# A change to a kernel

A Trainium2 kernel in raw Bass. Each change is traced through the code before it is run; then its result is given, and at the end why.

## The inputs

From the reference program:

~~~python
D_MODEL = 1024
BATCH = 1
SEQ = 256
DEPTH = 2
GRID_W = 64
CTX_LEN = 256
N_MIXERS = 2
EXPAND = 2
E_HY = EXPAND * D_MODEL
FILTER_EMB = 33
FILTER_WIDTH = 64
DECAY_TARGET = 1e-2
FAST_DECAY_PCT = 0.3
SLOW_DECAY_PCT = 1.5
MAX_DECAY = math.log(DECAY_TARGET) / FAST_DECAY_PCT
MIN_DECAY = math.log(DECAY_TARGET) / SLOW_DECAY_PCT
HEAD_DIM = 128
N_HEADS = (EXPAND * D_MODEL) // HEAD_DIM
N_KV = N_HEADS // 4
GROUP = N_HEADS // N_KV
QD = N_HEADS * HEAD_DIM
KVD = N_KV * HEAD_DIM
ROPE_AXIS_DIM = HEAD_DIM // 2
ROPE_THETA = 10000.0
Q_BLOCK = 128
EPS = 1e-6
W_LRU = D_MODEL // 2
LRU_BLOCKS = 8
LRU_C = 8.0
CONV_K = 4
SSM_HEAD_DIM = 64
SSM_D_INNER = D_MODEL
SSM_HEADS = SSM_D_INNER // SSM_HEAD_DIM
SSM_GROUPS = 2
SSM_STATE = 128
SSM_CHUNK = 128
SSM_CONV_CH = SSM_D_INNER + 2 * SSM_GROUPS * SSM_STATE
ATTN_HEAD_DIM = 64
ATTN_Q_HEADS = (D_MODEL // 2) // ATTN_HEAD_DIM
ATTN_KV_HEADS = 2
WINDOW = 128
ATTN_BLOCK = WINDOW
IN_COLS = sum(_SEG)
PEER_HEADS = 8
def setup_inputs(seed=0):
    out = dict(first_inputs(seed))
    for name, value in second_inputs(seed + 1).items():
        if name != "x":
            out[name + "_2"] = value
    return out
def setup_inputs(seed=0):
    import zlib
    import numpy as np
    out = dict(_drawn_inputs(seed))
    spreads = {}
    factors = {'hy_conv_b': 3.066,
     'hy_fb1': 6.618,
     'hy_fb2': 5.535,
     'hy_fb3': 4.985,
     'hy_freq': 4.307,
     'at_q_g': 7.492,
     'at_k_g': 8.0,
     'rg_conv_b_2': 3.534,
     'rg_ba_2': 64.0,
     'rg_bx_2': 47.316,
     'ssm_conv_b_2': 4.157,
     'ssm_d_2': 6.722,
     'ssm_norm_g_2': 5.216,
     'attn_sinks_2': 8.0}
    for name, (base, spread) in spreads.items():
        noise = np.random.default_rng([zlib.crc32(name.encode()), seed]).standard_normal(out[name].shape)
        drawn = base * np.exp(spread * noise) if base else spread * noise
        out[name] = __import__('jax').numpy.asarray(drawn.astype(out[name].dtype))
    for name, factor in factors.items():
        out[name] = (out[name] * factor).astype(out[name].dtype)
    return out
~~~

## The kernel

This version passes the check below. Parts that the changes do not touch are left out, as marked.

~~~python
from contextlib import ExitStack
import numpy as np
import concourse.bass as bass
from concourse import mybir
ALU = mybir.AluOpType
ACT = mybir.ActivationFunctionType
AX_X = mybir.AxisListType.X
F32 = mybir.dt.float32
F32R = mybir.dt.float32r
U32 = mybir.dt.uint32
P = 128
D = 1024
T = 256
T2 = 2 * T
KT = D // P
DEPTH = 2
CHUNK = 2048
UNITS = 4
UNIT = CHUNK // UNITS
RING = 4
E_HY = 2 * D
ADA_EARLY, ADA_LATE = 8, 16
CT = E_HY // P
HEADS, KV_HEADS = 16, 4
# ... lines 25 to 34 left out
CONST = [("ident", P), ("ones", P), ("iota", P), ("causal", P), ("eps6", 1), ("eps5", 1), ("sel", 2)]
HYC = [("re", 2 * T), ("im", 2 * T), ("sn", 2 * T), ("rex", 2 * P), ("ire", 2 * T), ("iim", 2 * T),
       ("z", T)]
ROPE = [("cos", T), ("sin", T), ("rot", P)]
# ... lines 39 to 44 left out
def columns(table):
    at, out = 0, {}
    for name, n in table:
        out[name] = (at, n)
        at += n
    return out, at
class Uses:
    def __init__(self, n):
        self.n, self.base = n, 0
    def at(self, off, i=0, per=0):
        k = self.base + off
        return k % self.n, (k // self.n + i * (per // self.n) if per else k // self.n)
def program(nc, A, out):
    ctx = ExitStack()
    with ctx:
# ... lines 60 to 65 left out
        def table(name, layout):
            at, n = columns(layout)
            t = sb(name, [P, n])
            return t, {k: t[:, a:a + m] for k, (a, m) in at.items()}
# ... lines 70 to 77 left out
        ident, ones, iota = C["ident"], C["ones"], C["iota"]
        RES, VEC = 2 * KT * T, columns(VEC1)[1]
        ARENA = 38160
# ... lines 81 to 84 left out
        arena = nc.alloc_sbuf_tensor_at("arena", [P, ARENA], F32, offset=base + 4 * RES)
        def arena_r(name, at, words):
            return nc.alloc_sbuf_tensor_at(name, [P, words], F32R, offset=base + 4 * (RES + at))
        vec_t = arena[:, ARENA - VEC:]
        V1 = {k: vec_t[:, a:a + m] for k, (a, m) in columns(VEC1)[0].items()}
        class Carve:
            def __init__(self, at=0, mem=arena):
                self.at, self.mem = at, mem
            def take(self, *shape):
                n = int(np.prod(shape))
                ap = self.mem[:, self.at:self.at + n]
                self.at += n
                assert self.at <= ARENA, self.at
# ... lines 98 to 106 left out
        bank = [ctx.enter_context(nc.psum_tensor(f"bank{b}", [P, 512], F32)) for b in range(8)]
        H1_R = view(arena_r("h1_r", 0, 2 * KT * T2)[:, :], 2 * KT)
        H1_HI, H1_LO = H1_R[:, 0:KT, :], H1_R[:, KT:, :]
        c1 = Carve(2 * KT * T2)
        YG_AT = c1.at
# ... lines 112 to 124 left out
        PR4_AT = c1.at
# ... lines 126 to 132 left out
        end1 = c1.at
        ADAROW = arena[:, YG_AT:YG_AT + ADA_EARLY * 256].rearrange("p (n c) -> p n c", n=ADA_EARLY)
        HF = Carve(YG_AT + 2 * 3072).take(4, T)
        keep = BLOCKS * T + 2 * UNITS * UNIT
        KEEP1 = arena[:, keep:keep + P]
        SILC = arena[:, keep + P:keep + 3 * P].rearrange("p (k s) -> p k s", s=32)
        LROW = arena[:, keep + 3 * P:keep + 5 * P]
# ... lines 140 to 142 left out
        SQ1 = arena[:, 0:KT * T2].rearrange("p (k t) -> p k t", k=KT)
# ... lines 144 to 147 left out
        KR = c2.take(KV_HEADS, T2)
        VR = c2.take(KV_HEADS, T2)
        QR = c2.take(HEADS, T)
        ZG = c2.take(HEADS, T)
        SQA = c2.take(512)
        RSA = c2.take(512)
        QN = c2.take(512)
        RT1 = c2.take(512)
        RT2 = c2.take(512)
        QF = c2.take(512)
        VS = c2.take(4, P)
        PRB = c2.take(4, 512)
        PTR = c2.take(4, 512)
        STAT = c2.take(4, 4)
        rope_at, rope_n = columns(ROPE)
        rope_t = c2.take(rope_n)
        RO = {k: rope_t[:, a:a + m] for k, (a, m) in rope_at.items()}
        assert max(c2.at, end1) <= BLOCKS * T, (c2.at, end1)
        OG = arena[:, 0:HEADS * T].rearrange("p (h t) -> p h t", h=HEADS)
        og_r = H1_R.rearrange("p a t -> p (a t)")
        OG_LO, OG_HI = view(og_r[:, 0:HEADS * T], HEADS), view(og_r[:, HEADS * T:2 * HEADS * T], HEADS)
        c3 = Carve()
        SQ = c3.take(KT, T)
        MU = c3.take(T)
        RS = c3.take(T)
        PRJ_AT = c3.at
        PRJ = c3.take(34, T)
        MIX_AT = c3.at
        MIX = c3.take(16, T)
        RG_AT = c3.at
# ... lines 178 to 192 left out
        end3 = c3.at
# ... lines 194 to 203 left out
        G = arena[:, 0:BLOCKS * T].rearrange("p (j t) -> p j t", j=BLOCKS)
        c5 = Carve(0, arena_r("peer_r", BLOCKS * T, 2 * UNITS * UNIT + 4 * T))
        SPLIT = c5.take(UNITS, 2, UNIT)
        GPR = c5.take(2, 2, T)
        GA = Carve(BLOCKS * T + c5.at).take(T)
        c5 = Carve(BLOCKS * T)
        OHA = c5.take(8, P)
        OHB = c5.take(8, P)
        PAIR = c5.take(3, T)
# ... lines 213 to 220 left out
        WK_AT = c6.at
# ... lines 222 to 231 left out
        assert c6.at <= MAIN * T, c6.at
# ... lines 233 to 251 left out
        split_lo = sem("split_lo")
        unit_used = sem("unit_used")
        wide_in = sem("wide_in")
        part_hi = sem("part_hi")
        part_lo = sem("part_lo")
        bank_free = sems("bank_free", 2)
# ... lines 258 to 273 left out
        B = [Uses(1), Uses(1)]
        stored = sem("stored")
        def wide(ap, axis, n):
            shape = list(ap.shape)
            shape.insert(axis, n)
# ... lines 279 to 285 stand in the diff
                       (f"peer{l}", MAIN, 1), (f"post{l}", EARLY // 2, 0)]
        first, uses, at, used = {}, {}, 0, [0, 0]
# ... lines 288 to 294 stand in the diff
            full, rest = divmod(n, RING)
            if full > 1:
                with e.Fori(0, full) as i:
                    for j in range(RING):
                        yield i, j
            else:
                for j in range(full * RING):
                    yield 0, j
            for j in range(rest):
                yield full, j
        def slot_of(name, i, j):
# ... lines 306 to 311 stand in the diff
            s, r = slot_of(name, i, j)
            pe.wait_ge(w_landed[s], 16 * (r + 1))
            return wring[:, s, :]
        def wait_done(e, name, i, j):
            s, r = slot_of(name, i, j)
# ... lines 317 to 330 left out
        SPLIT_PHASES = [(name, n) for name, n, _ in PHASES if name != "ada" and name[:3] != "pre"]
        split_first, at = {}, 0
        for name, n in SPLIT_PHASES:
            split_first[name] = at
            at += n * UNITS
        def unit_of(name, i, q):
            return split_first[name] + UNITS * RING * i + q
        def raw_quarter(name, i, j, q):
            return wring[:, slot_of(name, i, j)[0], q * UNIT:(q + 1) * UNIT]
        def hi_quarter(act, name, i, j, q, n, buf):
            s, r = slot_of(name, i, j)
            act.wait_ge(w_landed[s], 16 * (r + 1))
            act.wait_ge(unit_used, n + 1)
            act.activation(SPLIT[:, buf, 0, :], raw_quarter(name, i, j, q), ACT.Copy).then_inc(split_hi, 1)
        def lo_quarter(v, name, i, j, q, n, buf, last):
            v.wait_ge(split_hi, n + 1)
            v.tensor_tensor(SPLIT[:, buf, 1, :], raw_quarter(name, i, j, q), SPLIT[:, buf, 0, :].bitcast(F32),
                            ALU.subtract).then_inc(split_lo, 1)
# ... lines 349 to 358 left out
        def mm3(pe, out_ap, w_hi, w_lo, x_hi, x_lo, start, stop, **kw):
            pe.matmul(out_ap, w_hi, x_hi, start=start, stop=False, **kw)
            pe.matmul(out_ap, w_hi, x_lo, start=False, stop=False, **kw)
            return pe.matmul(out_ap, w_lo, x_hi, start=False, stop=stop, **kw)
        piece = lambda ap, q: ap[:, 4 * q:4 * q + 4, :]
        def parts_scalar(act, src, hi):
            for q in range(UNITS):
                act.activation(piece(hi, q), piece(src, q), ACT.Copy).then_inc(part_hi, 1)
        def parts_vector(v, src, hi, lo, base):
# ... lines 368 to 388 stand in the diff
                work(0, 0)
            if full > 1:
                with e.Fori(0, full - 1) as i:
                    for j in range(RING):
                        work(i, j + 1)
                        drain(i, j)
            lead = (full - 1) if full > 1 else 0
            for j in range(n - RING * lead):
                if RING * lead + j + 1 < n:
                    work(lead, j + 1)
                drain(lead, j)
        def hi_chunk(act, name):
            def work(i, j):
                for q in range(UNITS):
                    hi_quarter(act, name, i, j, q, unit_of(name, i, UNITS * j + q), q)
            return work
        def hi_rest(act, name):
            work = hi_chunk(act, name)
            for j in range(1, 8):
                work(0, j)
        def lo_chunk(v, name):
            def work(i, j):
                for q in range(UNITS):
                    lo_quarter(v, name, i, j, q, unit_of(name, i, UNITS * j + q), q, q == UNITS - 1)
            return work
        def wait_product(e, name, i, j):
            e.wait_ge(unit_used, unit_of(name, i, UNITS * j + UNITS - 1) + 1 + UNITS)
        def ada_scalar(act):
            act.wait_ge(vec_in, 16)
            act.wait_ge(silc_ready, 1)
            act.activation(SILC[:, :, 0:2], V1["c"].rearrange("p (k s) -> p k s", s=2), ACT.Silu).then_inc(silc_ready, 1)
        def ada_rows_of(pe, ap, w):
            for k in range(KT):
                q = slice(32 * (k % 4), 32 * (k % 4) + 32)
# ... lines 423 to 428 left out
        def ada_tensor(pe):
# ... lines 430 to 434 left out
            for j in range(ADA_EARLY):
                w = wait_chunk(pe, "ada", j // RING, j % RING)
                b, u = bank_of("ada", j // RING, j % RING)
                pe.wait_ge(bank_free[b], u + 1)
                ada_rows_of(pe, bank[b], lambda k: w[:, k * 256:(k + 1) * 256]).then_inc(
                    chunk_done[slot_of("ada", j // RING, j % RING)[0]], 1)
                if j:
                    turn(j - 1)
            turn(ADA_EARLY - 1)
        def ada_bias(v, ap, src, at, n):
            return v.tensor_tensor(ap.rearrange("p (n s) -> p n s", s=2), src.rearrange("p (n s) -> p n s", s=2),
                                   wide(V1["ada_b"][:, at:at + n], 2, 2), ALU.add)
        def ada_scale(v, l):
            v.scalar_tensor_tensor(adag[:, l], adac[:, l, 8:16], 1.0, wide(V1["norm_g"][:, 8 * l:8 * l + 8], 2, 2),
                                   ALU.add, ALU.mult)
        def ada_vector(v):
            for j in range(ADA_EARLY):
                b, _ = bank_of("ada", j // RING, j % RING)
                wait_done(v, "ada", j // RING, j % RING)
                v.tensor_copy(ADAROW[:, j, :], bank[b][:, 0:256]).then_inc(bank_free[b], 1)
                v.drain().then_inc(ada_rows, 1)
            sums_vector(v, 0)
            v.wait_ge(ada_cols, ADA_EARLY)
            ada_bias(v, KEEP1[:, 0:4 * ADA_EARLY], bank[2][:, 0:4 * ADA_EARLY], 0, 2 * ADA_EARLY)
# ... lines 459 to 471 left out
        def rms_scalar(act, l):
# ... lines 473 to 478 left out
            act.activation(H1_HI[:, :, T:T2], TM1[:, :, T:T2], ACT.Copy).then_inc(h_ready, 1)
# ... lines 480 to 484 left out
        def sums_vector(v, l):
# ... lines 486 to 488 left out
            v.tensor_tensor(TM1, X, wide(RS1, 1, KT), ALU.mult).then_inc(rs_ready, 1)
        def rms_vector(v, l):
# ... lines 491 to 495 left out
            v.tensor_copy(H1_HI[:, :, 0:T], TM1[:, :, 0:T])
            v.drain()
            v.tensor_tensor(H1_LO[:, :, 0:T], TM1[:, :, 0:T], H1_HI[:, :, 0:T].bitcast(F32), ALU.subtract)
            v.wait_ge(h_ready, 2 * l + 1)
            v.tensor_tensor(H1_LO[:, :, T:T2], TM1[:, :, T:T2], H1_HI[:, :, T:T2].bitcast(F32),
# ... lines 501 to 573 left out
        def tile_product3(pe, name, i, j, t, width):
            pe.wait_ge(bank_free[t], uses[name][t] + j + RING * i + 1)
            for q in (2 * t, 2 * t + 1):
                pe.wait_ge(split_lo, unit_of(name, i, UNITS * j + q) + 1)
# ... lines 578 to 582 left out
                mm.then_inc(unit_used, 1)
        def wait_tile(e, name, i, j, t):
            e.wait_ge(unit_used, unit_of(name, i, UNITS * j + 2 * t + 1) + 1 + UNITS)
        def hyena_tensor(pe):
# ... lines 587 to 595 left out
                tile_product3(pe, "hy_in", i, 2 * j, 0, T2)
                tile_product3(pe, "hy_in", i, 2 * j, 1, T2)
            def tail(i, j):
# ... lines 599 to 620 left out
                tile_product3(pe, "hy_in", i, 2 * j + 1, 0, T2)
                pe.wait_ge(ada_rows, ADA_EARLY + c + 1)
# ... lines 623 to 628 left out
                tile_product3(pe, "hy_in", i, 2 * j + 1, 1, T2)
# ... lines 630 to 649 left out
        def hyena_scalar(act):
# ... lines 651 to 656 left out
            with act.Fori(0, CT // 2) as i:
                for j in range(2):
# ... lines 659 to 673 left out
                    wait_tile(act, "hy_in", i, 2 * j + 1, 1)
                    act.wait_ge(yg_done, c + 1)
                    act.activation(ZS1, bank[1][:, :], ACT.Silu).then_inc(bank_free[1], 1)
                    act.drain().then_inc(zs_ready, 1)
                    hi(i, 2 * j + 2, 1)
        def two(ap):
            return ap.rearrange("p (s t) -> p s t", s=2)
        def hyena_vector(v):
# ... lines 682 to 687 left out
            def conv(c, q, src):
                o, s = two(CX[:, q, :]), two(src)
# ... lines 690 to 696 left out
            def lo(i, j, part):
                for q in (2 * part, 2 * part + 1):
                    lo_quarter(v, "hy_in", i, j, q, unit_of("hy_in", i, UNITS * j + q), q, q == UNITS - 1)
            lo(0, 0, 0)
            lo(0, 0, 1)
            def head(i, j):
# ... lines 703 to 711 left out
                wait_tile(v, "hy_in", i, 2 * j, 0)
                conv(c, 0, bank[0][:, :]).then_inc(bank_free[0], 1)
                lo(i, 2 * j + 1, 0)
                wait_tile(v, "hy_in", i, 2 * j, 1)
                conv(c, 1, bank[1][:, :]).then_inc(bank_free[1], 1)
                v.drain()
                v.tensor_tensor(U, CX[:, 0, :], CX[:, 1, :], ALU.mult).then_inc(u_ready, 1)
            def tail(i, j):
                c = 2 * i + j
                lo(i, 2 * j + 1, 1)
                wait_tile(v, "hy_in", i, 2 * j + 1, 0)
                conv(c, 2, bank[0][:, :]).then_inc(bank_free[0], 1)
                lo(i, 2 * j + 2, 0)
                v.wait_ge(ada_cols, ADA_EARLY + c + 1)
                late = KEEP1[:, 4 * ADA_EARLY:96].rearrange("p (c n) -> p c n", c=ADA_LATE)
                bias = V1["ada_b"][:, 2 * ADA_EARLY:48].rearrange("p (c n) -> p c n", c=ADA_LATE)
                v.tensor_tensor(late[:, c, :].rearrange("p (n s) -> p n s", s=2),
                                bank[2][:, 256:260].rearrange("p (n s) -> p n s", s=2), wide(bias[:, c, :], 2, 2),
# ... lines 730 to 738 left out
                v.tensor_tensor(pr[0], ur, wide(KSPEC[:, 0:2, :], 2, 2), ALU.mult)
                v.tensor_tensor(pr[1], ui, wide(KSPEC[:, 3:5, :], 2, 2), ALU.mult)
                v.tensor_tensor(pr[2], ur, wide(KSPEC[:, 3:5, :], 2, 2), ALU.mult)
                v.tensor_tensor(pr[3][:, 0], ui[:, 0], wide(KSPEC[:, 2, :], 1, 2), ALU.mult)
                v.tensor_tensor(pr[3][:, 1], ui[:, 1], wide(KSPEC[:, 1, :], 1, 2), ALU.mult).then_inc(uspec_free, 1)
# ... lines 744 to 759 left out
        def add_gated(v, name, l, seqs):
            def add(i, j):
                n = i * RING + j
                b, _ = bank_of(name, i, j)
# ... lines 764 to 768 left out
                a.then_inc(bank_free[b], 1)
            ahead(v, 8, lo_chunk(v, name), add, started=True)
# ... lines 771 to 780 left out
        qsq, qss, qsd, qn_ready, qrot, qf_ready = (sem(n) for n in ("qsq", "qss", "qsd", "qn_ready", "qrot", "qf_ready"))
# ... lines 782 to 792 left out
        def kv_tensor(pe):
            for i, j in turns(pe, 4):
                tile_product3(pe, "kv", i, j, 0, T2)
                tile_product3(pe, "kv", i, j, 1, T2)
        def kv_scalar(act):
            def drain_head(i, g):
                wait_tile(act, "kv", i, g, 0)
                act.activation(KR[:, g, :], bank[0][:, :], ACT.Copy).then_inc(bank_free[0], 1)
                wait_tile(act, "kv", i, g, 1)
                act.activation(VR[:, g, :], bank[1][:, :], ACT.Copy).then_inc(bank_free[1], 1)
            ahead(act, KV_HEADS, hi_chunk(act, "kv"), drain_head)
            hi_chunk(act, "q")(0, 0)
            act.drain()
            for g in range(KV_HEADS):
                act.activation(PRB[:, g, :], KR[:, g, :], ACT.Square).then_inc(ksq, 1)
        def gather(act, name, dst, func, n, started=False):
            def drain_bank(i, j):
                b, _ = bank_of(name, i, j)
                wait_product(act, name, i, j)
                act.activation(dst[:, i * RING + j, :], bank[b][:, :], func).then_inc(bank_free[b], 1)
            ahead(act, n, hi_chunk(act, name), drain_bank, started)
        pairs = lambda ap: ap.rearrange("p (n a) t -> p n (a t)", a=2)
        def prep_tensor(pe):
            for g in range(KV_HEADS):
                pe.wait_ge(ksq, g + 1)
                pe.matmul(bank[2 + g][:, :], ones, PRB[:, g, :], start=True, stop=True).then_inc(kss, 1)
            for g in range(KV_HEADS):
# ... lines 820 to 824 left out
        def turn_tensor(pe):
            for g in range(KV_HEADS):
                pe.wait_ge(kn_ready, g + 1)
                pe.wait_ge(rope_in, 16)
                pe.matmul(bank[2 + g][:, 0:T], RO["rot"], KR[:, g, 0:T], start=True, stop=True).then_inc(krot, 1)
        def prep_scalar(act):
            for g in range(KV_HEADS):
                act.wait_ge(kss, g + 1)
                act.activation(PTR[:, g, :], bank[2 + g][:, :], ACT.Sqrt, scale=1.0 / P, bias=C["eps6"]).then_inc(ksd, 1)
            for g in range(KV_HEADS):
                act.wait_ge(vt_done, g + 1)
                act.activation(VR[:, g, :], bank[6 + g % 2][:, :], ACT.Copy).then_inc(v_ready, 1)
        def prep_vector(v):
            for name, n in (("kv", KV_HEADS), ("q", 8)):
                work = lo_chunk(v, name)
# ... lines 840 to 854 stand in the diff
                v.tensor_tensor(RT1[:, 0:T], KR[:, g, 0:T], RO["cos"], ALU.mult)
# ... lines 856 to 868 stand in the diff
                pe.wait_ge(qsq, n + 1)
# ... lines 870 to 876 stand in the diff
                pe.wait_ge(k_ready, KV_HEADS)
            def pair(g, pp, more):
                n = 2 * g + pp
                pe.wait_ge(qf_ready, n + 1)
                for q in range(4):
                    pe.matmul(bank[4 + q][:, :], QF[:, q * P:(q + 1) * P], KR[:, g, :],
# ... lines 883 to 888 stand in the diff
                        mm = pe.transpose(bank[4 + q][:, k * P:(k + 1) * P], PRB[:, q, k * P:(k + 1) * P], ident)
                    mm.then_inc(pt_done, 1)
                pe.wait_ge(vs_ready, g + 1)
                pe.wait_ge(og_done, 2 * n + 2)
                for a in range(2):
                    pe.wait_ge(pt_ready, 4 * n + 2 * a + 2)
                    for k in range(4):
                        mm = pe.matmul(bank[2 + a][:, 0:T], VS[:, k, :], PTV[:, a, k, :], start=(k == 0), stop=(k == 3))
                    mm.then_inc(pv_done, 1)
                if more:
                    rotate(n + 1)
            head_pairs(pe, first, pair)
        def heads_scalar(act):
            act.drain().then_inc(q_in, 1)
            qr = pairs(QR)
# ... lines 904 to 911 left out
            def pair(g, pp, more):
                n = 2 * g + pp
                if more:
                    square(n + 1)
                for q in range(4):
                    act.wait_ge(nmax_ready, 4 * n + q + 1)
                    act.activation(PRB[:, q, :], bank[4 + q][:, :], ACT.Exp, scale=SCALE, bias=STAT[:, 1, q:q + 1],
                                   accum_out=STAT[:, 2, q:q + 1]).then_inc(p_exp, 1)
                if pp == 0:
                    act.wait_ge(og_done, 2 * n + 2)
# ... lines 922 to 931 stand in the diff
        def heads_vector(v):
            v.sem_inc(og_done, 2)
            v.wait_ge(rope_in, 16)
            v.wait_ge(q_in, 1)
            def normed(n):
                v.wait_ge(qsd, n + 1)
                v.reciprocal(RSA, RSA)
                v.drain()
                v.scalar_tensor_tensor(QN, pairs(QR)[:, n, :], V1["q_g"], RSA, ALU.mult, ALU.mult).then_inc(qn_ready, 1)
                v.drain()
# ... lines 942 to 948 stand in the diff
                v.drain()
                normed(0)
                rotated(0)
            def pair(g, pp, more):
                n = 2 * g + pp
                for q in range(4):
                    v.wait_ge(s_done, 4 * n + q + 1)
                    v.reduce_max(STAT[:, 0, q:q + 1], bank[4 + q][:, :], AX_X)
                    v.drain()
                    v.tensor_scalar(STAT[:, 1, q:q + 1], STAT[:, 0, q:q + 1], -SCALE, None, ALU.mult).then_inc(nmax_ready, 1)
                for q in range(4):
                    v.wait_ge(p_exp, 4 * n + q + 1)
# ... lines 961 to 966 stand in the diff
                    v.wait_ge(pv_done, 2 * n + a + 1)
                    v.tensor_tensor(OG[:, 2 * n + a, :], bank[2 + a][:, 0:T], ZG[:, 2 * n + a, :],
                                    ALU.mult).then_inc(og_done, 1)
                if more:
                    rotated(n + 1)
            head_pairs(v, first, pair)
# ... lines 973 to 992 left out
        def norm_vector(v, q, src, centred, g, b, dst, parts):
            v.drain().then_inc(ln_in, 1)
            v.wait_ge(ln_mu, q + 1)
            v.tensor_tensor(centred, src, wide(MU, 1, KT), ALU.subtract).then_inc(ln_xc, 1)
# ... lines 997 to 999 left out
            v.tensor_tensor(centred, centred, wide(RS, 1, KT), ALU.mult)
# ... lines 1001 to 1004 left out
            if parts:
                split_activations(v, dst, *parts)
# ... lines 1007 to 1044 left out
        def proj_tensor(pe, l):
# ... lines 1046 to 1050 left out
            product3(pe, f"proj{l}", 17, h_hi, h_lo1, T, KT)
        def proj_scalar(act, l):
            name = f"proj{l}"
            def drain_bank(i, j):
                b, _ = bank_of(name, i, j)
                wait_product(act, name, i, j)
                act.activation(PRJ2[:, i * RING + j, :], bank[b][:, :], ACT.Copy).then_inc(bank_free[b], 1)
            ahead(act, 17, hi_chunk(act, name), drain_bank)
# ... lines 1059 to 1107 left out
        def lru_scalar(act, l):
# ... lines 1109 to 1122 left out
            act.activation(PRJ[:, Z0:Z0 + 8, :], PRJ[:, Z0:Z0 + 8, :], ACT.Silu)
# ... lines 1124 to 1126 left out
        def lru_vector(v, l):
            L = LV[l]
            name = f"proj{l}"
            work = lo_chunk(v, name)
# ... lines 1131 to 1134 left out
            for t in range(4):
                work(2, t)
                b, u = bank_of(name, 0, t // 2)
                v.wait_ge(bank_free[b], u + 2)
# ... lines 1139 to 1242 left out
        def ssm_scalar(act, l):
            with act.Fori(0, SSM_GROUPS) as g:
                n = 2 * l + g
                for q in range(2):
                    act.wait_ge(bc_conv, 2 * n + q + 1)
                    act.activation(BC[:, q, :], BC[:, q, :], ACT.Silu).then_inc(bc_ready, 1)
                for t in range(-1, 4):
                    if t < 3:
                        m, par = 4 * n + t + 1, (t + 1) % 2
                        act.wait_ge(x_conv, m + 1)
                        act.activation(XS[:, par, :], CV, ACT.Silu).then_inc(x_ready, 1)
# ... lines 1254 to 1265 left out
        def ssm_vector(v, l):
# ... lines 1267 to 1273 left out
            with v.Fori(0, SSM_GROUPS) as g:
# ... lines 1275 to 1282 left out
                def decayed(t):
# ... lines 1284 to 1287 left out
                    v.tensor_tensor(EX1[:, par], EX1[:, par], wide(BC[:, 1, P:2 * P], 1, 2), ALU.mult).then_inc(m_ready, 1)
# ... lines 1289 to 1378 left out
        def window_vector(v, l):
# ... lines 1380 to 1394 left out
            for m0 in range(4):
                m, sm, st = 4 * l + m0, SM[m0 % 2], ST[m0 % 2]
                for hh in range(2):
# ... lines 1398 to 1403 left out
                    v.tensor_tensor(view(sm[:, hh, :], 2), view(sm[:, hh, :], 2), wide(st[:, 4, c], 2, T),
# ... lines 1405 to 1410 left out
        def residual_vector(v, l):
            def add(i, j):
                n = i * RING + j
                b, _ = bank_of(f"out{l}", i, j)
                wait_product(v, f"out{l}", i, j)
                v.scalar_tensor_tensor(tmp[:, n, :], h[:, n, :], ALPHA, bank[b][:, 0:T], ALU.mult,
                                       ALU.add).then_inc(bank_free[b], 1)
            ahead(v, 8, lo_chunk(v, f"out{l}"), add, started=True)
# ... lines 1419 to 1429 left out
        pair = PAIR.rearrange("p q (n t) -> p q n t", t=8).unsqueeze(4)
        def peer_units(e, name, unit, begin=None, middle=None):
            def step(i, j, more):
                n = UNITS * j + 2
                if more:
                    unit(i, j + 1, 0, unit_of(name, i, n), 2)
                if middle:
                    middle(i, j)
                if more:
                    unit(i, j + 1, 1, unit_of(name, i, n + 1), 3)
                    n += 2
                unit(i, j, 2, unit_of(name, i, n), n % UNITS)
                unit(i, j, 3, unit_of(name, i, n + 1), (n + 1) % UNITS)
            for q in range(2):
                unit(0, 0, q, unit_of(name, 0, q), q)
            if begin:
                begin()
            with e.Fori(0, MAIN // RING - 1) as i:
# ... lines 1448 to 1451 left out
        def peer_tensor(pe, l):
            name = f"peer{l}"
            product3(pe, f"wq{l}", 4, h_hi, h_lo2, T, KT)
# ... lines 1455 to 1463 left out
            for i, j in turns(pe, EARLY // 2):
                w = wait_chunk(pe, f"pre{l}", i, j)
                b, u = bank_of(f"pre{l}", i, j)
                pe.wait_ge(bank_free[b], u + 1)
# ... lines 1468 to 1477 left out
            with pe.Fori(0, GROUPS // 4) as i:
                for b in range(4):
# ... lines 1480 to 1483 left out
                    for s in range(4):
                        t = 4 * (b % 2) + s
                        mm = pe.matmul(bank[4 + b][:, s * P:(s + 1) * P], OHA[:, t, :], OHB[:, t, :], start=True, stop=True)
                    mm.then_inc(g_done, 1)
            def tensor_unit(i, j, q, n, buf):
                if q == 0:
                    b, use = bank_of(name, i, j)
                    pe.wait_ge(bank_free[b], use + 1)
# ... lines 1492 to 1495 left out
                pe.wait_ge(split_lo, n + 1)
                for m in range(4):
                    w = slice(m * P, (m + 1) * P)
                    w_hi, w_lo = SPLIT[:, buf, 0, w], SPLIT[:, buf, 1, w]
                    if q < 2:
                        k = 4 * q + m
                        mm = mm3(pe, bank[bank_of(name, i, j)[0]][:, 0:T], w_hi, w_lo, h_hi[:, k, :], h_lo2[:, k, :],
                                 k == 0, k == KT - 1)
                    else:
                        d = 4 * (q - 2) + m
                        mm = mm3(pe, bank[4 + d // 2][:, (d % 2) * T:(d % 2 + 1) * T], w_hi, w_lo, GPR[:, j % 2, 0, :],
                                 GPR[:, j % 2, 1, :], False, True, skip_group_check=True)
                mm.then_inc(unit_used, 1)
            peer_units(pe, name, tensor_unit)
            name = f"post{l}"
            for i, j in turns(pe, EARLY // 2):
                for q in range(UNITS):
# ... lines 1513 to 1515 left out
                    pe.wait_ge(split_lo, unit_of(name, i, UNITS * j + q) + 1)
                    for m in range(4):
                        w, d = slice(m * P, (m + 1) * P), m0 + m
                        mm = mm3(pe, bank[4 + d // 2][:, (d % 2) * T:(d % 2 + 1) * T], SPLIT[:, q, 0, w],
                                 SPLIT[:, q, 1, w], GPR[:, par, 0, :], GPR[:, par, 1, :], False, True,
                                 skip_group_check=True)
                    mm.then_inc(unit_used, 1)
        def peer_scalar(act, l):
            name = f"peer{l}"
            def drain_q(i, j):
                b, _ = bank_of(f"wq{l}", i, j)
                wait_product(act, f"wq{l}", i, j)
                act.activation(pairs(Q8)[:, j, :], bank[b][:, :], ACT.Copy).then_inc(bank_free[b], 1)
            ahead(act, 4, hi_chunk(act, f"wq{l}"), drain_q)
# ... lines 1530 to 1533 left out
            if l + 1 < DEPTH:
                act.dma_start(wide_t[:], A["wide"][l + 1]).then_inc(wide_in, 16)
            def early(i, j):
                b, _ = bank_of(f"pre{l}", i, j)
                wait_done(act, f"pre{l}", i, j)
                act.activation(pairs(G)[:, MAIN // 2 + RING * i + j, :], bank[b][:, :], ACT.Gelu).then_inc(bank_free[b], 1)
            last = EARLY // 2 // RING - 1
            with act.Fori(0, last) as i:
# ... lines 1542 to 1552 left out
            with act.Fori(0, GROUPS // 4) as i:
# ... lines 1554 to 1557 left out
            def gelu(i, j):
                b, _ = bank_of(name, i, j)
                act.wait_ge(unit_used, unit_of(name, i, UNITS * j) + UNITS)
                act.wait_ge(gp_ready, BLOCKS * l + RING * i + j + 2)
                act.activation(GA, bank[b][:, 0:T], ACT.Gelu).then_inc(bank_free[b], 1)
            peer_units(act, name, lambda *a: hi_quarter(act, name, *a),
                       begin=lambda: act.wait_ge(unit_used, unit_of(name, 0, 2) + UNITS), middle=gelu)
            for i, j in turns(act, EARLY // 2):
                hi_chunk(act, f"post{l}")(i, j)
        def peer_pool(pool, l):
            pool.wait_ge(pair_ready, l + 1)
# ... lines 1569 to 1575 stand in the diff
        def top16(v, width):
            for a in range(TOP):
                v.max(V16[:, a, 0:8], WK[:, a, 0, 0:width])
            v.drain()
            for a in range(TOP):
                v.max_index(I16[:, a, 0:8], V16[:, a, 0:8], WK[:, a, 0, 0:width])
                v.match_replace(WK[:, a, 1, 0:width], V16[:, a, 0:8], WK[:, a, 0, 0:width], -3.0e38)
            v.drain()
            for a in range(TOP):
                v.max(V16[:, a, 8:16], WK[:, a, 1, 0:width])
            v.drain()
            for a in range(TOP):
                v.max_index(I16[:, a, 8:16], V16[:, a, 8:16], WK[:, a, 1, 0:width])
            v.drain()
        def peer_vector(v, l):
            name = f"peer{l}"
            by_turn = lambda ap: ap.rearrange("p (n a) k -> p n a k", a=TOP)
            work = lo_chunk(v, f"wq{l}")
            for j in range(4):
                work(0, j)
            v.wait_ge(sc_in, 8 * (l + 1))
            with v.Fori(0, 2 * ROWS // TOP) as i:
# ... lines 1598 to 1604 left out
            with v.Fori(0, NR // TOP) as i:
                for a in range(TOP):
                    v.tensor_tensor(view(WK[:, a, 0, :], TOPK), wide(tv4[:, i, a, 0, :], 2, TOPK),
                                    wide(tv4[:, i, a, 1, :], 1, TOPK), ALU.add)
# ... lines 1609 to 1614 left out
            v.tensor_tensor(g0, BV, wide(BV[:, :, 0], 2, TOPK), ALU.subtract).then_inc(gate_in, 1)
# ... lines 1616 to 1623 left out
            for m in range(2):
                v.drain()
                v.tensor_tensor(eq, wide(PAF[:, m, :], 2, TOPK), wide(iota[:, 0:TOPK], 1, NR * TOPK), ALU.is_equal)
                v.drain()
                v.tensor_tensor(EQ2.rearrange("p n (k a) -> p n k a", a=TOPK), EQ.rearrange("p n (k a) -> p n k a", a=TOPK),
                                wide(tif[:, :, m, :], 2, TOPK), ALU.mult)
# ... lines 1630 to 1636 left out
            v.tensor_tensor(g0, g0, wide(MXS[:, 1, :], 2, TOPK), ALU.mult)
            v.drain().then_inc(ijg_ready, 1)
            v.wait_ge(pair_ready, l + 1)
            v.drain()
            def gated(b, x):
                v.wait_ge(g_in, GROUPS * l + x + 5)
# ... lines 1643 to 1648 stand in the diff
                                        pair[:, 0, 2 * i + b // 2, t, :], ALU.is_equal, ALU.mult)
                a.then_inc(hot, 1)
            hots(0, 0)
            hots(0, 1)
            with v.Fori(0, GROUPS // 4 - 1) as i:
# ... lines 1654 to 1666 left out
            def gate(i, j):
                b, use = bank_of(name, i, j)
                v.wait_ge(bank_free[b], use + 2)
                v.wait_ge(unit_used, unit_of(name, i, UNITS * j - 2) + UNITS)
# ... lines 1671 to 1678 left out
            def kept(i, j, par):
                v.wait_ge(unit_used, unit_of(name, i, UNITS * j + 2 * par) - 2 + UNITS)
# ... lines 1681 to 1684 left out
            for i, j in turns(v, EARLY // 2):
                for q in range(UNITS):
                    if q % 2 == 0:
                        kept(i, j, q // 2)
                    lo_quarter(v, name, i, j, q, unit_of(name, i, UNITS * j + q), q, q == UNITS - 1)
            v.wait_ge(unit_used, unit_of(name, 0, UNITS * EARLY // 2) + UNITS)
            for b in range(4):
                v.scalar_tensor_tensor(pairs(tmp)[:, b, :], pairs(h_hi)[:, b, :].bitcast(F32), ALPHA, bank[4 + b][:, :],
                                       ALU.mult, ALU.add)
            v.drain()
            for b in range(4):
                v.scalar_tensor_tensor(pairs(tmp)[:, b, :], pairs(h_lo2)[:, b, :].bitcast(F32), ALPHA,
                                       pairs(tmp)[:, b, :], ALU.mult, ALU.add)
        block = ctx.enter_context(nc.Block())
        @block.sync
        def _(sp):
            sp.dma_start(vec_t, A["vec"]).then_inc(vec_in, 16)
            for j in range(2):
                stream_chunk(sp, "ada", A["w_ada"], 0, j, j)
            sp.dma_start(const_t[:], A["const"]).then_inc(tables_in, 16)
            sp.dma_start(hyc_t, A["hyc"]).then_inc(tables_in, 16)
            for j in range(2, RING):
                stream_chunk(sp, "ada", A["w_ada"], 0, j, j)
            sp.dma_start(X, A["xin"]).then_inc(x_in, 16)
            for j in range(RING, ADA_EARLY):
                stream_chunk(sp, "ada", A["w_ada"], j // RING, j % RING, j)
# ... lines 1711 to 1713 left out
            sp.dma_start(wide_t[:], A["wide"][0]).then_inc(wide_in, 16)
            stream(sp, "hy_out", A["w_hyout"], 8)
            stream(sp, "kv", A["w_kv"], 4)
# ... lines 1717 to 1719 left out
            for l in range(DEPTH):
# ... lines 1721 to 1723 left out
                two = A[f"w_peer{l}"].rearrange("(n a) p c -> n p a c", a=2)
                stream_pairs(sp, f"pre{l}", two[:, :, :, 0:KT * P])
                stream(sp, f"peer{l}", A[f"w_peer{l}"], MAIN)
                stream_pairs(sp, f"post{l}", two[:, :, :, KT * P:])
# ... lines 1728 to 1731 left out
        def _(pool):
            with pool.Fori(0, ADA_LATE) as c:
                pool.wait_ge(late_done, c + 1)
                pool.dma_start(LATE, A["w_ada"][ADA_EARLY + c]).then_inc(late_landed, 16)
# ... lines 1736 to 1740 left out
        def _(act):
# ... lines 1742 to 1747 left out
            parts_scalar(act, YG, YG_HI)
            hi_rest(act, "hy_out")
            sums_scalar(act, 1)
            rms_scalar(act, 1)
            kv_scalar(act)
# ... lines 1753 to 1759 stand in the diff
            parts_scalar(act, OG, OG_HI)
            hi_rest(act, "at_out")
            act.wait_ge(wide_in, 48)
            norm_scalar(act, 0, PRJ[:, 0:8, :])
            for l in range(DEPTH):
# ... lines 1765 to 1769 left out
                hi_chunk(act, f"out{l}")(0, 0)
# ... lines 1771 to 1777 left out
        def _(v):
# ... lines 1779 to 1783 left out
            add_gated(v, "hy_out", 0, 2)
# ... lines 1785 to 1788 left out
            lo_chunk(v, "at_out")(0, 0)
            parts_vector(v, OG, OG_HI, OG_LO, UNITS)
# ... lines 1791 to 1796 left out
            for l in range(DEPTH):
# ... lines 1798 to 1801 left out
                lo_chunk(v, f"out{l}")(0, 0)
                parts_vector(v, MIX, MIX_HI, MIX_LO, (2 + l) * UNITS)
# ... lines 1804 to 1809 left out
        def _(pe):
            for s in chunk_done:
                pe.sem_inc(s, 1)
            for s in bank_free:
                pe.sem_inc(s, 1)
            pe.sem_inc(unit_used, UNITS)
# ... lines 1816 to 1819 left out
            pe.wait_ge(h_ready, 2)
            hyena_tensor(pe)
            product3(pe, "hy_out", 8, YG_HI, YG_LO, T2, 16, parts=0)
            sums_tensor(pe, 1)
            pe.wait_ge(h_ready, 4)
# ... lines 1825 to 1831 stand in the diff
            norm_tensor(pe, 0, X)
            pe.sem_inc(rg_act, 2)
            pe.sem_inc(g_done, 2)
            pe.sem_inc(g_in, 4)
            for l in range(DEPTH):
# ... lines 1837 to 1841 left out
                product3(pe, f"out{l}", 8, MIX_HI, MIX_LO, T, 16, parts=(2 + l) * UNITS)
# ... lines 1843 to 1845 left out
def tiles(w, order, kt):
    k, n = w.shape
    t = w.reshape(kt, P, n // P, P).transpose(2, 1, 0, 3)[list(order)].reshape(len(order), P, kt * P)
    per = CHUNK // (kt * P)
    return np.ascontiguousarray(t.reshape(-1, per, P, kt * P).transpose(0, 2, 1, 3).reshape(-1, P, CHUNK))
# ... lines 1851 to 1855 left out
def constants():
# ... lines 1857 to 1868 left out
    re, sn = np.cos(ang), -np.sin(ang)
# ... lines 1870 to 1875 left out
    iim = -np.sin(ang).T * (2.0 / T2)
# ... lines 1877 to 1882 left out
    z = np.concatenate([lin, np.cos(arg), -np.sin(arg)], 1).astype(f).T
# ... lines 1884 to 1893 left out
    rot = np.zeros((P, P))
    for base in (0, 64):
        for c in range(32):
            rot[base + c + 32, base + c] = -1
            rot[base + c, base + c + 32] = 1
    rope = np.concatenate([np.cos(angle.astype(f)).T, np.sin(angle.astype(f)).T, rot], 1).astype(f)
    return const, amask.reshape(P, -1), hyc, np.ascontiguousarray(d.astype(f)), rope
def layout(a):
# ... lines 1902 to 1917 left out
    lay, wide = [], []
    for l in range(DEPTH):
# ... lines 1920 to 1934 left out
        wide.append(np.concatenate([
# ... lines 1936 to 1939 left out
    at = a["at_w_in"][0]
    arrays = {
        "const": const, "vec": vec, "lay": np.stack(lay), "wide": np.stack(wide), "hyc": hyc, "decay": decay, "rope": rope, "w4": w4, "xin": x,
        "w_ada": a["ada_w"].reshape(2, KT, P, 12, 256).transpose(0, 3, 2, 1, 4).reshape(24, P, CHUNK),
        "w_hy": tiles(a["hy_w_in"][0], hy, KT), "w_hyout": tiles(a["hy_w_out"][0], range(8), 16),
        "w_kv": tiles(at, [t for g in range(4) for t in (16 + g, 20 + g)], KT),
        "w_q": tiles(at, range(16), KT), "w_z": tiles(at, range(24, 40), KT),
# ... lines 1947 to 1972 left out
~~~

## The check

Each version is built for the chip and then run in the instruction-level simulator with its race detector on. The run must end, and the outputs must be finite and agree with the reference within bounds. A version can fail by a data race, a semaphore race, a deadlock, NaN or inf, wrong values, a read of memory that it has not written, or a refusal by the build. The simulator fills memory that was never written with NaN and refuses most reads of bytes that still belong to an earlier tile.

## Change 1, to the kernel above

~~~diff
--- before.py
+++ after.py
@@ -279,7 +279,7 @@
             return ap.unsqueeze(axis).to_broadcast(shape)
         def col(ap, c):
             return ap.unsqueeze(2)[:, c, :]
-        PHASES = [("ada", ADA_EARLY, 1), ("hy_in", 32, 2), ("hy_out", 8, 1), ("kv", 4, 2), ("q", 8, 1), ("z", 8, 1),
+        PHASES = [("ada", ADA_EARLY, 1), ("hy_in", 32, 2), ("hy_out", 8, 1), ("kv", 4, 2), ("q", 8, 1), ("z", 8, 3),
                   ("at_out", 8, 1)]
         for l in range(DEPTH):
             PHASES += [(f"proj{l}", 17, 1), (f"out{l}", 8, 1), (f"wq{l}", 4, 1), (f"pre{l}", EARLY // 2, 1),
@@ -288,7 +288,7 @@
         for name, n, banks in PHASES:
             first[name], uses[name] = at, list(used)
             for k in range(n):
-                for b in {0: (), 1: ((at + k) % 2,), 2: (0, 1)}[banks]:
+                for b in {0: (), 1: ((at + k) % 2,), 2: (0, 1), 3: (1,)}[banks]:
                     used[b] += 1
             at += n
         def turns(e, n):
@@ -306,6 +306,8 @@
             k = first[name] + j
             return k % RING, k // RING + i
         def bank_of(name, i, j):
+            if name == "z":
+                return 1, uses[name][1] + RING * i + j
             b = (first[name] + j) % 2
             return b, uses[name][b] + j // 2 + (RING // 2) * i
         def wait_chunk(pe, name, i, j):
@@ -368,21 +370,23 @@
             for q in range(UNITS):
                 v.wait_ge(part_hi, base + q + 1)
                 v.tensor_tensor(piece(lo, q), piece(src, q), piece(hi, q).bitcast(F32), ALU.subtract).then_inc(part_lo, 1)
+        def chunk3(pe, name, i, j, x_hi, x_lo, width, kt, parts=None):
+            b, u = bank_of(name, i, j)
+            pe.wait_ge(bank_free[b], u + 1)
+            for q in range(UNITS):
+                c = unit_of(name, i, UNITS * j + q)
+                pe.wait_ge(split_lo, c + 1)
+                if parts is not None:
+                    pe.wait_ge(part_lo, parts + q + 1)
+                for m in range(UNIT // P):
+                    t, k = divmod(q * (UNIT // P) + m, kt)
+                    w = slice(m * P, (m + 1) * P)
+                    mm = mm3(pe, bank[b][:, t * width:(t + 1) * width], SPLIT[:, q, 0, w], SPLIT[:, q, 1, w],
+                             x_hi[:, k, :], x_lo[:, k, :], k == 0, k == kt - 1)
+                mm.then_inc(unit_used, 1)
         def product3(pe, name, n, x_hi, x_lo, width, kt, parts=None):
             for i, j in turns(pe, n):
-                b, u = bank_of(name, i, j)
-                pe.wait_ge(bank_free[b], u + 1)
-                for q in range(UNITS):
-                    c = unit_of(name, i, UNITS * j + q)
-                    pe.wait_ge(split_lo, c + 1)
-                    if parts is not None:
-                        pe.wait_ge(part_lo, parts + q + 1)
-                    for m in range(UNIT // P):
-                        t, k = divmod(q * (UNIT // P) + m, kt)
-                        w = slice(m * P, (m + 1) * P)
-                        mm = mm3(pe, bank[b][:, t * width:(t + 1) * width], SPLIT[:, q, 0, w], SPLIT[:, q, 1, w],
-                                 x_hi[:, k, :], x_lo[:, k, :], k == 0, k == kt - 1)
-                    mm.then_inc(unit_used, 1)
+                chunk3(pe, name, i, j, x_hi, x_lo, width, kt, parts)
         def ahead(e, n, work, drain, started=False):
             full, rest = divmod(n, RING)
             if not started:
@@ -840,15 +844,14 @@
                 for i, j in turns(v, n):
                     work(i, j)
             work = lo_chunk(v, "z")
+            work(0, 0)
             for g in range(KV_HEADS):
-                work(0, g)
                 v.wait_ge(ksd, g + 1)
                 v.reciprocal(PTR[:, g, :], PTR[:, g, :])
                 v.drain()
                 v.scalar_tensor_tensor(KR[:, g, :], KR[:, g, :], V1["k_g"], PTR[:, g, :],
                                        ALU.mult, ALU.mult).then_inc(kn_ready, 1)
-            for j in range(KV_HEADS, 8):
-                work(0, j)
+            work(0, 1)
             for g in range(KV_HEADS):
                 v.drain()
                 v.wait_ge(krot, g + 1)
@@ -856,13 +859,16 @@
                 v.tensor_tensor(RT2[:, 0:T], bank[2 + g][:, 0:T], RO["sin"], ALU.mult)
                 v.drain()
                 v.tensor_tensor(KR[:, g, 0:T], RT1[:, 0:T], RT2[:, 0:T], ALU.add).then_inc(k_ready, 1)
+            work(0, 2)
         def head_pairs(e, first, pair):
             first()
-            with e.Fori(0, KV_HEADS - 1) as g:
-                for pp in range(2):
-                    pair(g, pp, True)
-            for pp in range(2):
-                pair(KV_HEADS - 1, pp, pp == 0)
+            for n in range(2 * KV_HEADS):
+                pair(n // 2, n % 2, n < 2 * KV_HEADS - 1)
+        Z_HI, Z_LO = H1_HI[:, :, 0:T], H1_LO[:, :, 0:T]
+        def z_out(act, j):
+            b, _ = bank_of("z", 0, j)
+            wait_product(act, "z", 0, j)
+            act.activation(pairs(ZG)[:, j, :], bank[b][:, :], ACT.Silu).then_inc(bank_free[b], 1)
         def heads_tensor(pe):
             pe.wait_ge(q_in, 1)
             def squares(n):
@@ -870,7 +876,7 @@
                 pe.matmul(bank[0][:, :], ones, SQA, start=True, stop=True).then_inc(qss, 1)
             def rotate(n):
                 pe.wait_ge(qn_ready, n + 1)
-                pe.matmul(bank[1][:, :], RO["rot"], QN, start=True, stop=True).then_inc(qrot, 1)
+                pe.matmul(bank[0][:, :], RO["rot"], QN, start=True, stop=True).then_inc(qrot, 1)
             def first():
                 squares(0)
                 rotate(0)
@@ -883,6 +889,8 @@
                               start=True, stop=True).then_inc(s_done, 1)
                 if more:
                     squares(n + 1)
+                if n + 2 < 8:
+                    chunk3(pe, "z", 0, n + 2, Z_HI, Z_LO, T, KT)
                 for q in range(4):
                     pe.wait_ge(p_ready, 4 * n + q + 1)
                     for k in range(4):
@@ -922,10 +930,14 @@
                     act.activation(VS, view2(VR[:, g, :], 4), ACT.Copy).then_inc(vs_ready, 1)
                 if more:
                     root(n + 1)
+                if n + 3 < 8:
+                    hi_chunk(act, "z")(0, n + 3)
                 for q in range(4):
                     act.wait_ge(pt_done, 4 * n + q + 1)
                     act.activation(PTV[:, q // 2, :, (q % 2) * P:(q % 2 + 1) * P], view2(bank[4 + q][:, :], 4),
                                    ACT.Copy).then_inc(pt_ready, 1)
+                if n + 2 < 8:
+                    z_out(act, n + 2)
             head_pairs(act, first, pair)
         def view2(ap, a):
             return ap.rearrange("p (a b) -> p a b", a=a)
@@ -942,7 +954,7 @@
                 v.tensor_tensor(two(RT1), two(QN), wide(RO["cos"], 1, 2), ALU.mult)
             def rotated(n):
                 v.wait_ge(qrot, n + 1)
-                v.tensor_tensor(two(RT2), two(bank[1][:, :]), wide(RO["sin"], 1, 2), ALU.mult)
+                v.tensor_tensor(two(RT2), two(bank[0][:, :]), wide(RO["sin"], 1, 2), ALU.mult)
                 v.drain()
                 v.tensor_tensor(QF, RT1, RT2, ALU.add).then_inc(qf_ready, 1)
             def first():
@@ -961,6 +973,8 @@
                     v.reciprocal(STAT[:, 3, q:q + 1], STAT[:, 2, q:q + 1])
                     v.drain()
                     v.tensor_scalar(PRB[:, q, :], PRB[:, q, :], STAT[:, 3, q:q + 1], None, ALU.mult).then_inc(p_ready, 1)
+                if n + 3 < 8:
+                    lo_chunk(v, "z")(0, n + 3)
                 if more:
                     normed(n + 1)
                 for a in range(2):
@@ -1569,7 +1583,7 @@
             for i in range(GROUPS // 2):
                 for half in range(2):
                     pool.wait_ge(g_done, GROUPS * l + 2 * i + half + 1)
-                    for s in range(4):
+                    for s in range(1, 4):
                         a = pool.tensor_scalar(OHB[:, 4 * half + s, :], iota, pair[:, 2, i, 4 * half + s, :], None,
                                                ALU.is_equal)
                     a.then_inc(hot_b, 1)
@@ -1643,6 +1657,8 @@
                 v.tensor_tensor(G4[:, x, :, MAIN:], view(bank[4 + b][:, :], 4)[:, :, MAIN:], G4[:, x, :, MAIN:], ALU.mult)
             def hots(i, b):
                 v.wait_ge(g_done, GROUPS * l + 4 * i + b + 1)
+                t = 4 * (b % 2)
+                v.tensor_scalar(OHB[:, t, :], iota, pair[:, 2, 2 * i + b // 2, t, :], None, ALU.is_equal)
                 for s in range(4):
                     t = 4 * (b % 2) + s
                     a = v.tensor_scalar(OHA[:, t, :], iota, pair[:, 1, 2 * i + b // 2, t, :],
@@ -1753,7 +1769,10 @@
             gather(act, "q", pairs(QR), ACT.Copy, 8, started=True)
             hi_chunk(act, "z")(0, 0)
             prep_scalar(act)
-            gather(act, "z", pairs(ZG), ACT.Silu, 8, started=True)
+            hi_chunk(act, "z")(0, 1)
+            z_out(act, 0)
+            hi_chunk(act, "z")(0, 2)
+            z_out(act, 1)
             heads_scalar(act)
             hi_chunk(act, "at_out")(0, 0)
             act.wait_ge(og_done, HEADS + 2)
@@ -1825,7 +1844,8 @@
             kv_tensor(pe)
             product3(pe, "q", 8, H1_HI[:, :, 0:T], H1_LO[:, :, 0:T], T, KT)
             prep_tensor(pe)
-            product3(pe, "z", 8, H1_HI[:, :, 0:T], H1_LO[:, :, 0:T], T, KT)
+            for j in range(2):
+                chunk3(pe, "z", 0, j, Z_HI, Z_LO, T, KT)
             turn_tensor(pe)
             heads_tensor(pe)
             product3(pe, "at_out", 8, OG_HI, OG_LO, T, 16, parts=UNITS)
~~~

### Trace

1. The hunks in order.
   - `PHASES`: "z" gets bank code 3, and `{... 3: (1,)}` counts only bank 1.
   - `bank_of`: "z" returns bank 1 with `uses["z"][1] + RING*i + j`.
   - `chunk3`: the body of `product3` taken out.
   - `prep_vector`: z `work` only for chunks 0, 1, 2.
   - `head_pairs`: unrolled into 8 pairs. `Z_HI`, `Z_LO` and `z_out` are added.
   - `heads_tensor`: rotation moves from bank 1 to bank 0, and z chunk n+2 is added.
   - `heads_scalar`: `hi_chunk` n+3 and `z_out` n+2 are added.
   - `heads_vector`: `rotated` reads bank 0, and `lo_chunk` n+3 is added.
   - `peer_pool` leaves out s=0 of `OHB`; `hots` on the Vector engine writes it.
   - Scalar main: the z gather becomes `z_out` 0 and 1 with hi chunks 1 and 2. Tensor main: chunks 0 and 1 only.

2. Bank counts. Uses per bank are 4 after ada, 36 after hy_in, 40 after hy_out, 44 after kv and 48 after q. z chunk 0 waits `bank_free[1]` for 49, which is 1 initial plus 48. Chunk 7 waits for 56, reached by seven `z_out`. at_out starts at chunk 68, so bank 0 waits 49 (present) and bank 1 waits 57 = 1+48+8. Later phases use the same table, so the totals agree.

3. Can bank 0 serve squares and rotation both? The squares(n) matmul is read by the Scalar root, giving `qsd`; the Vector engine waits `qsd` and increments `qn_ready`; `rotate` waits `qn_ready`. Hence the root read is over before the rotation writes. Next, squares(n+1) follows `pe.wait_ge(qf_ready, n + 1)`, incremented after `rotated` read the bank and drained. That order holds. The last q drain of bank 0 precedes `q_in` through `act.drain()`. at_out writes bank 0 only after `part_lo`, behind all pairs.

4. Does the prologue hang? Scalar: hi z0, prep, hi z1 (needs z0 used), `z_out(0)`, hi z2 (needs z1 used), `z_out(1)`. Vector: lo z0, k-norm loop, lo z1, rotation loop, lo z2. Tensor: prep, z0, z1, `turn_tensor`. z0 needs lo z0, which comes first on Vector. z1 needs lo z1, which needs hi z1 and so z0. `krot` comes after z1. Each wait has an earlier supplier.

5. Does a pair hang? Pair 0: the Tensor engine runs scores, squares(1), then z2, whose split came from the prologue and whose bank came from `z_out(1)`. Scalar hi z3 waits for z2's units and then serves `pt_done`; Vector lo z3 comes after its `p_ready` increments. Middle, n=3: z5 needs lo z5 from pair 2 and `z_out(4)` from pair 2. Last with z, n=5: z7, no hi 8. No cycle. The units stay in order: z's units all come before at_out's first, and `unit_used` n+1 matches four buffers.

6. Is `ZG` ready when read? Pair n reads `ZG[:, 2n+a, :]`, chunk n. `z_out(n)` runs on Scalar in pair n-2 (or the prologue), before the Exp increments of `p_exp` that Vector waits for in pair n. The Trainium skill calls the ScalarE queue strict FIFO. Closed.

7. Which bytes does a delayed z product read? `Z_HI` is `H1_HI[:, :, 0:T]`. `H1_R` comes from `arena_r("h1_r", 0, 2 * KT * T2)`, at `base + 4 * (RES + 0)`, and the arena starts at `base + 4 * RES`. So `H1_HI` is arena words 0 to 4095, and `Z_HI[:, k]` is words 512k to 512k+255. `H1_LO` is 4096 to 8191. Who writes there during the pairs? `OG = arena[:, 0:HEADS * T]` is words 0 to 4095, with `OG[:, h]` at 256h. So `OG[:, 2n]` has exactly the bytes of `Z_HI[:, n]`. In the old order all z products ended before `heads_tensor`, so this alias was dead space by then.

8. Run the pairs. Pair 0: z2 precedes the value products on the Tensor engine; `OG[:, 0]` waits `pv_done` 1, so z2 reads intact data. Vector then writes `OG[:, 0]` and `OG[:, 1]`, and `rotated(1)` gives `qf_ready` 2. Pair 1: the Tensor engine waits `qf_ready` 2 and later runs z3, whose k=0 products use words 0 to 255. Those now hold head 0's gated output, not the normalised activation. Pair 3: z5 has k=0, 1 and 2 replaced. Pair 5: z7 has k=0 to 4 replaced, five of eight contraction tiles. `Z_LO` still holds the old residual.

9. Is that a race rather than an ordered overwrite? Forward: z(n+2) reads come before the value matmuls, and matmuls complete in program order by the Trainium skill, so `pv_done` covers them. Backward: `rotated` has `v.drain()` between the OG write and the `qf_ready` increment, and z(n+3) comes after that wait. Both directions are ordered. No race arises from the alias; stale-free but wrong operands are read.

10. Could the bytes be NaN or unwritten? OG is probabilities times values times a Silu gate, finite, written under the same arena. Chunks 3 to 7 fill `ZG` heads 6 to 15, which scale `OG` and go through at_out to every later layer. Ten of sixteen gates are wrong by whole terms, not rounding.

11. The `OHB` split: Vector waits `g_done` for its half before writing t=0 or 4, the same free condition as Pool, and the last `hot` increment follows it in order. Vector already reads `pair[:, 1]` after `pair_ready`. The Tensor engine's waits before reading `OHB` are left out. The operands are SBUF float32 with a pointer scalar, legal for the engine.

12. Weighing: counts, banks and waits close; the alias of `OG` over `Z_HI` is certain on every schedule and ordered by semaphores. The forecast is finite but wrong outputs at the comparison.

Verdict before the run: it gives wrong values (chance of passing: 4 in 100).

### Result

The version read memory that it had not written, or went out of bounds.

~~~text
RuntimeError: Attempt to read data for sbuf tensor h1_r_52 (id: 15) accessed memory that's potentially conflicting with
  - arena_51 (line 85, 
~~~

## Trying a fix

Steps 7 and 8 found it: the message's `h1_r_52` is the delayed z product's `Z_HI`, and the conflicting `arena_51` is `OG`, written over words 0 to 4095. The message is cut after line 85. `OG` needs other bytes; its own gates' `ZG` slots die at that write.

~~~diff
--- before.py
+++ after.py
@@ -164,5 +164,5 @@
         RO = {k: rope_t[:, a:a + m] for k, (a, m) in rope_at.items()}
         assert max(c2.at, end1) <= BLOCKS * T, (c2.at, end1)
-        OG = arena[:, 0:HEADS * T].rearrange("p (h t) -> p h t", h=HEADS)
+        OG = ZG
         og_r = H1_R.rearrange("p a t -> p (a t)")
         OG_LO, OG_HI = view(og_r[:, 0:HEADS * T], HEADS), view(og_r[:, HEADS * T:2 * HEADS * T], HEADS)
~~~

Each head's product now replaces exactly its own gate, after that gate is read. Later `z_out` calls write other chunks. `OG_HI` and `OG_LO` still enter `h1_r` only after `og_done` covers chunk 7's products. No space is added. The risks are a left-out writer that reuses the `ZG` bytes before `parts_vector` finishes, and a later fault hidden so far, perhaps in the `OHB` split. Both look less likely than a pass. Chance of passing: 84 in 100.

The patched version passed the check.

The run confirms that `OG = ZG` removes the refused read and that outputs agree; it was not run on a chip. The patch cures the fault: `Z_HI` keeps its bytes until `OG_HI` and `OG_LO` are written after the pairs. It adds no wait and gives up no part of the change, only the gates' values after use. The forecast's left-out writer into the `ZG` bytes was a guess; the run showed none. The `OHB` hunk was not tested alone.

## Why change 1 failed

The rule comes from the message and the stated check: most reads of bytes last written under one tensor's name are refused when made through another's. The kernel before the change had the same alias, but `product3(pe, "z", 8, ...)` stood before `heads_tensor`, so z was finished before any `OG` write.

A chip would be harmed too: by the code's own ordering, z chunks 3 to 7 would multiply gated output in place of one to five of the eight slices of `Z_HI`. That is not run.

The trace in hindsight. Steps 7 and 8 reached the real cause, and their addresses recount correctly. The error is in step 10: "finite, written under the same arena". It asked only whether the bytes had been written, and never under which name they were read. The write is through `arena`; the read is through `H1_R`, made by `arena_r("h1_r", 0, 2 * KT * T2)`, which calls `alloc_sbuf_tensor_at` for a separate tensor.

The check's own text, which refuses most reads of bytes that still belong to an earlier tile, together with those two allocations pointed to the refusal before the run. Step 12 then forecast wrong values at the final comparison and did not consider a refusal, which comes earlier, at an aliased read.

Step 9 stands: the pair code orders both directions. The bank, unit and semaphore counts of steps 2 to 6 agree with the patched version, which kept them and passed.

To carry over. When a change delays reads of a buffer that shares an address range with another named allocation, list the writes that now fall before each delayed read, and the name under which each was made. Most reads that follow an ordered overwrite made under another name meet the simulator's ownership check before any value is compared. Had both accesses used one name, that check would not refuse the read, and the wrong operand would have to show in the values.
